# A change to a kernel

A Trainium2 kernel in raw Bass. Each change is traced through the code before it is run; then its result is given, and at the end why.

## The inputs

From the reference program:

~~~python
D_MODEL = 1024
BATCH = 1
SEQ = 512
DEPTH = 1
POOL_WINDOWS = (2, 4, 8, 16)
N_POOL_GROUPS = len(POOL_WINDOWS)
POOL_GROUP_DIM = D_MODEL // 8
POOL_WIDTH = N_POOL_GROUPS * POOL_GROUP_DIM
SSD_WIDTH = D_MODEL
SSD_HEAD_DIM = 64
SSD_HEADS = SSD_WIDTH // SSD_HEAD_DIM
SSD_GROUPS = 2
HEADS_PER_GROUP = SSD_HEADS // SSD_GROUPS
SSD_STATE = 128
SSD_CONV = 4
SSD_CHUNK = 128
CONV_DIM = SSD_WIDTH + 2 * SSD_GROUPS * SSD_STATE
MIX_WIDTH = POOL_WIDTH + SSD_WIDTH
IN_PROJ_DIM = POOL_WIDTH + SSD_WIDTH + CONV_DIM + SSD_HEADS
PEER_HEADS = 8
PEER_TOPK = 16
N_KEYS = 128
N_EXPERTS = N_KEYS * N_KEYS
D_KEY = 256
PEER_BLOCK = 128
N_MOD = 6
EPS = 1e-6
N_META = 16
CHUNK = 64
N_PAD = CHUNK - N_META
GLA_HEADS = 4
GLA_DK = 128
GLA_DV = 256
GLA_KEY = GLA_HEADS * GLA_DK
GLA_VAL = GLA_HEADS * GLA_DV
GATE_RANK = 16
GATE_TAU = 16.0
SSM_WIDTH = D_MODEL
SSM_GROUP = 16
SSM_GROUPS = SSM_WIDTH // SSM_GROUP
SSM_STATE = 64
D_FF = 4 * D_MODEL
Q_END = GLA_KEY
def setup_inputs(seed=0):
    out = dict(first_inputs(seed))
    for name, value in second_inputs(seed + 1).items():
        if name != "x":
            out[name + "_2"] = value
    return out
def setup_inputs(seed=0):
    import zlib
    import numpy as np
    out = dict(_drawn_inputs(seed))
    spreads = {}
    factors = {'norm_mix': 4.142,
     'norm_ffn': 4.466,
     'pool_b': 7.705,
     'conv_b': 4.951,
     'ssd_norm': 5.695,
     'a_re_2': 8.0,
     'b_re_2': 3.555,
     'b_im_2': 3.54,
     'c_re_2': 3.595,
     'c_im_2': 3.537,
     'b_glu_2': 4.681}
    for name, (base, spread) in spreads.items():
        noise = np.random.default_rng([zlib.crc32(name.encode()), seed]).standard_normal(out[name].shape)
        drawn = base * np.exp(spread * noise) if base else spread * noise
        out[name] = __import__('jax').numpy.asarray(drawn.astype(out[name].dtype))
    for name, factor in factors.items():
        out[name] = (out[name] * factor).astype(out[name].dtype)
    return out
~~~

## The kernel

This version passes the check below. Parts that the changes do not touch are left out, as marked.

~~~python
import numpy as np
from contextlib import ExitStack, contextmanager
import concourse.bass as bass
# ... lines 4 to 9 stand in the diff
AX = mybir.AxisListType
P = 128
D, T = 1024, 512
KT = D // P
EPS = 1e-6
POOL_G = 4
HEADS, HD = 16, 64
CH = 128
NCH = T // CH
PH, TOPK, NKEY = 8, 16, 128
SLOTS = PH * TOPK
META = 16
T2 = T + META
GLH, DV = 4, 256
GC = 64
GCH = [(0, META)] + [(META + GC * c, GC) for c in range(T // GC)]
S5G, S5H, S5N = 64, 16, 64
SB = 8
NB = T2 // SB
NBM = META // SB
NBT = NB - NBM
GP = P // S5H
T0 = P
TD = T - T0
DT = TD // P
EA = 48
ED = NKEY - EA
GCHUNK = 32
NGC = TD // GCHUNK
NGATH = 5
SPB = 8
NSPARSE = 2 * SLOTS
CONST = {}
_at = 0
for _n, _w in [("ident", P), ("causal", P), ("ones", P), ("swap", P), ("iota", P), ("iota16", 16), ("mask64", T2),
               ("mask128", T), ("invcnt", POOL_G * 16), ("cidx", NB), ("cmask", NB), ("kk", SB + 1), ("sgn", 1),
               ("nsgn", 1)]:
    CONST[_n] = (_at, _w)
    _at += _w
NCONST = _at
PAR = {}
_at = 0
for _n, _w in [("norm_mix", 8), ("norm_ffn", 8), ("norm_final", 8), ("ssd_norm", 8), ("b_ada", 48), ("pool_b", 4),
               ("pool_scale", 4), ("conv_w", 48), ("conv_b", 12), ("d_skip", 8), ("g_mix_pre", 8), ("g_mix_post", 8),
               ("g_ffn_pre", 8), ("g_ffn_post", 8), ("gla_norm", 8), ("b_gate", 4), ("d_skip_2", 8), ("b_glu", 16)]:
    PAR[_n] = (_at, _w)
    _at += _w
NPAR = _at
TWO_PI = 2.0 * np.pi
MAGIC = 12582912.0
C1 = 6.28125
C2 = float(np.float32(TWO_PI - 6.28125))
PI_IN = 3.1415925
STAGES = {
    "in": (24, 8, 1, T), "out": (8, 12, 1, T), "query": (16, 8, 1, T),
    "in2q": (4, 8, 1, T), "in2": (20, 8, 1, T2), "z": (8, 8, 1, T), "r": (8, 8, 1, T), "zs": (8, 8, 1, T), "ogla": (8, 8, 1, T),
    "glu": (16, 8, 1, T), "out2": (8, 8, 1, T), "ff1a": (16, 8, 1, T), "ff2a": (8, 8, 2, T), "ff1b": (16, 8, 1, T),
    "ff2b": (8, 8, 2, T),
}
SPLIT = ("in2q", "in2", "z", "r", "zs", "ogla", "glu", "out2", "ff1a", "ff2a", "ff1b", "ff2b")
NSLOT, SLOT = 4, 2048
SHARED = {
    "act_events": [("cact", 1), ("sq1", 1), ("rt1", 1), ("dt_raw", 1), ("conv_out", 12), ("dt_e", 1), ("eacs", 1),
                   ("cdec", 1), ("dte", 3), ("btok", 2), ("dec_e", 16), ("sq2", 1), ("rt2", 1), ("sq3", 1), ("rt3", 1),
                   ("rt5", 1), ("rt4", 1), ("alow", 2), ("ln_e", 1), ("ge1", 1),
                   ("ge2", 1), ("ge3", 1), ("ge4", 1), ("sq6", 4), ("rt6", 4), ("gs", 8),
                   ("rt7", 1), ("e2_set", 1), ("rt9", 1)],
    "act_1": [("sc_set", 16)],
    "act_2": [("gate_e", 1)],
    "act_3": [("slots_T", 3)],
    "act_4": [("vtok", 9), ("s5_S", 8)],
    "act_5": [("o_set", 8), ("s5_y", 8)],
    "pe_events": [("ss1", 1), ("dt_mm", 1), ("btok_mm", 2), ("cb_mm", 2), ("xs_mm", 8), ("st_mm", 6),
                  ("ss2", 1), ("pool_mm", 4), ("ss3", 1), ("ss5", 1), ("ss4", 1), ("alow_mm", 1), ("gate_mm", 4),
                  ("ss6", 4), ("ss7", 1), ("ss8", 1), ("ss9", 1)],
    "pe_1": [("row_mm", 16), ("sc_mm", 4), ("gla_tr", 9)],
    "pe_2": [("diag_mm", 16), ("slots_mm", 1), ("gla_sc", 8)],
    "pe_3": [("yoff_mm", 6), ("e_u", 128), ("gla_o", 8), ("s5_Smm", 8)],
    "pe_4": [("yt_mm", 8), ("e_y", 128), ("gla_st", 8), ("s5_Zmm", 16)],
    "pe_5": [("acol_mm", 1), ("s5_ymm", 8)],
# ... lines 90 to 119 left out
FREE = "free"
class Turn:
# ... lines 122 to 124 left out
    def do(self, ins, sem=None):
        if sem == FREE:
            return
        sem = sem or self.own
        later, sem = sem[0] == "~", sem.lstrip("~")
        ins.then_inc(self.sems[sem], 1)
        if self.i is None:
            self.base[sem] = self.base.get(sem, 0) + 1
            if later:
                return
            self.eng.wait_ge(self.sems[sem], self.sems.base(sem) + self.base[sem])
        else:
            self.k[sem] = self.k.get(sem, 0) + 1
            if later:
                return
            self.eng.wait_ge(self.sems[sem], self.i * self.per[sem] + (self.sems.base(sem) + self.base.get(sem, 0) + self.k[sem]))
# ... lines 141 to 151 left out
def build(nc, io):
    ctx = ExitStack()
    with ctx:
# ... lines 155 to 158 left out
        at = (nc.sbuf_base + 31) // 32 * 32
        A = nc.alloc_sbuf_tensor_at("arena", [P, ARENA], F32, offset=at)
# ... lines 161 to 171 left out
        X = NSLOT * SLOT
        XW = KT * T2
        H = X + XW
        R0 = H + XW
        def reg(off, n, parts=P):
            return A[0:parts, off:off + n]
        parts_r = {}
        def as_r(off, n, size, use="e"):
            for o in range(off, off + n, size):
                parts_r[use, o] = (size, nc.alloc_sbuf_tensor_at(f"{use}_r{o}", [P, size], F32R, offset=at + 4 * o))
        def rr(off, n, use="e"):
            o = max(o for w, o in parts_r if w == use and o <= off)
            assert off + n <= o + parts_r[use, o][0]
            return parts_r[use, o][1][:, off - o:off - o + n]
        def con(name, parts=P):
            a, w = CONST[name]
            return cst[0:parts, a:a + w]
        def pr(name, j=None):
            a, w = PAR[name]
            return par[:, a:a + w] if j is None else par[:, a + j:a + j + 1]
        def bank(b, w=512, parts=P):
            return PS[0:parts, b * 512:b * 512 + w]
        def pair(b, parts=P):
            return PS[0:parts, b * 1024:(b + 1) * 1024].rearrange("p (h x) -> p h x", h=2)[:, :, 0:T2 // 2]
        def halves(ap):
            return ap.rearrange("p (h x) -> p h x", h=2)
        def toks(off, n=KT):
            return reg(off, n * T2).rearrange("p (k t) -> p k t", k=n)[:, :, META:T2]
        def tok1(off):
            return reg(off + META, T)
        def bc(ap, shape):
            return ap.broadcast_to(shape)
        ident = con("ident")
        ones = con("ones")
        causal = con("causal")
        XRAW = R0
        XRW = 4 + T
        CONV = XRAW + 12 * XRW
        Z = CONV + 12 * T
        YMIX = Z + 8 * T
        POOLU = YMIX + 12 * T
        PUW = 16 + T
        PTMP = POOLU + 4 * PUW
        SEL = PTMP + 2 * PUW
        XDTE = SEL + 2048
        CBM = XDTE + 3072
        assert CBM + 1024 <= ARENA
        XDT = XRAW
        MB_ = XRAW + 4096
        PWT = CBM + 1024
        assert PWT + 512 <= ARENA
        YTOK = POOLU
        HST = H
        BTOK = H + 3072
        ADA = POOLU
        CACT = YMIX
        DTB = YMIX + 4 * T
        HHI, HLO = R0, R0 + KT * TD
        DHI, UHI = HLO + KT * TD, HLO + KT * TD + 2048
        ACTB = UHI + 2048
        QT = ACTB
        KEYS = QT + 16 * T
        SC = KEYS + 2048
        assert SC + 4 * 2048 == ACTB + EA * TD
        CAND = ACTB + EA * TD
        OH = CAND + 2048
        assert OH + 2048 <= ARENA
        IDXD, IDXU, GSP, DOT, WSP = (X + 128 * n for n in range(5))
        I1T, I2T, GT = (X + 640 + TD * n for n in range(3))
        WB = X + 640
        HS = WB + 4 * TD
        PV = HS + 1024
        PUI = PV + 256
        PIF = PUI + 256
        TV = PIF + 256
        TU = TV + 128
        TF = TU + 3 * 128
        SELX = TF + 2 * 128
        STG = CAND, PV + 1152
        assert STG[1] + 4096 <= R0 and SELX + 4 * 384 <= R0
        GB = 2
        OA, OB = UHI, UHI + GB * 512
        GATH = PV
        assert GATH + NGATH * 1024 <= R0
# ... lines 256 to 261 stand in the diff
        wh = lambda b: WB + 2 * TD * b + TD
        for o_, n_, size_ in ((HHI, 2 * KT * TD, TD), (DHI, 4096, 1024), (WB, 4 * TD, TD)):
            as_r(o_, n_, size_)
        for s_ in range(NSLOT):
            as_r(RING + s_ * SLOT, 1024, 1024)
        PROJ = R0
        PQ, PK, PVV, PU = (PROJ + T2 * n for n in (0, 4, 8, 16))
        XN = H
        XH1, QIN, KIN, PZG, RR = (PROJ + T2 * n for n in (24, 32, 36, 40, 48))
        KTOK = PROJ + 56 * T2
        VTOK, ST, SM = KTOK + 512, KTOK + 1536, KTOK + 2560
        DEC = SM + 256
        assert DEC + 36 <= ARENA
        LA, DD, EE, GUP = RR, RR + 4 * T2, KTOK, PZG
        WAH, WAL, SQM = PZG + 512, PZG + 640, PZG + 768
        YACC, SQ5, SQ4 = RR, XN, QIN
        assert YACC + KT * T <= YS and SQ4 + KT * T <= GUP and XRES + KT * T <= SQ4
        for o_ in (WAH, WAL):
            as_r(o_, P, P, "w")
        PZS, XH2, LAN = QIN, RR, KTOK
        UALL, YALL, Y8 = PU, PROJ, XN
        WW, CS, SSB, S2, MSK = (X + n for n in (0, 1024, 2080, 3136, 3664))
        assert MSK + 528 <= X + XW
        OTOK = SSB
        TT_, V8, YSB, UT = (PROJ + n for n in (0, 1024, 2048, 3072))
        assert UT + 2 * T2 <= PVV
        S5P = R0
        S5A = S5P + 4096
        DT5, AR5, TH5, PH5, MG1, SN1, CS1, FR, FI = (S5A + 192 + 64 * n for n in range(9))
        LR = S5A + 192 + 576
        LI, LMG = LR + 576, LR + 1152
        T5 = LR + 1728
        ANG = T5 + 1056
        BBP = ANG + 1056
        VT = BBP + 256
        assert VT + 1152 <= UHI + 2048
        TAB = POOLU
        WT, V9A, V9B, WWD, KALL, CSD = (TAB + n for n in (0, 1152, 2304, 3456, 5504, 7552))
        assert CSD + 2 * 1056 <= ARENA
        FF, FFH = R0, R0 + 16 * T2
        ff = lambda m: (m % 4) * 4 * T2 + m // 4 * T2
        MO = R0 + 32 * T2
        XH3 = R0 + 40 * T2
        SQ, E2 = R0 + 48 * T2, R0 + 56 * T2
        for o_, size_, use_ in ((XN, T2, "l"), (XH3, T2, "l"), (XH1, T2, "p"), (XH2, T2, "p"), (PVV, T2, "p"),
                                (PU, T2, "p"), (PZG, T2, "p"), (FF, 4 * T2, "f")):
            as_r(o_, 32 * T2 if use_ == "f" else XW, size_, use_)
        for s_ in range(NSLOT):
            as_r(RING + s_ * SLOT + 1024, 1024, 1024, "l")
        MO2 = R0
        acol = small[:, 0:64]
        dtcol = small[:, 64:128]
        aend = small[:, 128:192]
        cdec = small[:, 192:256]
        eacs = small[:, 256:320]
        dtecol = small[:, 320:336]
        mag8 = small[:, 256:320]
        g_sq, g_mid = gsc[:, 8:16], mod[:, 0:8]
        def wslot(s, kt, mcols=P):
            return reg(RING + s * SLOT, kt * mcols).rearrange("p (k m) -> p k m", k=kt)
        units, tiles, arr = {}, {}, {}
        u = t = 0
        a = [0] * NSLOT
        for name, (nt, kt, parts, w) in STAGES.items():
            units[name], tiles[name], arr[name] = u, t, list(a)
            u += nt * parts
            t += nt
            a = [x + nt * parts // NSLOT for x in a]
        su, SPLITS = {}, 0
        for name in SPLIT:
            su[name] = SPLITS
            SPLITS += STAGES[name][0] * STAGES[name][2]
        def hi_lo(q):
            return RING + 2 * (q % 2) * SLOT + 1024, RING + (2 * (q % 2) + 1) * SLOT + 1024
        def load_split(sp, names):
            for name in names:
                nt, kt, parts, w = STAGES[name]
                src = io["w_" + name]
                begun = name == "glu"
                first = su[name] == 0
# ... lines 342 to 352 left out
        def split_products(pe, name, rhs):
            nt, kt, parts, w = STAGES[name]
            with pe.Fori(0, nt // 4) as i:
                for j in range(4):
                    for p in range(parts):
# ... lines 358 to 362 left out
                        for k in range(kt):
                            xh, xl = rhs(p * kt + k)
                            for n, (w_, x_) in enumerate(((hi, xh), (hi, xl), (lo, xh))):
                                for h, (c0, cw) in enumerate([(META, T)] if w == T else [(0, T2 // 2), (T2 // 2, T2 // 2)]):
# ... lines 367 to 403 left out
        def stage_products(pe, name, rhs):
            nt, kt, parts, w = STAGES[name]
            cols = [(0, w)] if w <= 512 else [(0, w // 2), (w // 2, w // 2)]
            with pe.Fori(0, nt // 4) as i:
                for j in range(4):
                    for p in range(parts):
# ... lines 410 to 414 left out
                        for k in range(kt):
                            for h, (c0, cw) in enumerate(cols):
# ... lines 417 to 458 left out
        def _(sp):
# ... lines 460 to 570 left out
            sp.dma_start(A[:, X:X + XW].rearrange("p (k t) -> p k t", k=KT)[:, :, META:T2],
                         io["spill"].rearrange("p (k t) -> p k t", k=KT)).then_inc(S["x_back"], 16)
            load_split(sp, ("glu", "out2", "ff1a", "ff2a", "ff1b", "ff2b"))
            for k in range(KT):
                sp.wait_ge(S["h_end"], S.base("h_end") + k + 1)
                sp.dma_start(io["out"][k * P:(k + 1) * P, :], tok1(X + k * T2)).then_inc(S["stored"], 16)
            sp.wait_ge(S["stored"], S.base("stored") + 16 * KT)
        @block.gpsimd
        def _(pool):
# ... lines 580 to 586 left out
            pool.dma_start(reg(X, KT * T).rearrange("p (k t) -> p k t", k=KT), io["xT"].rearrange("(k p) t -> p k t", p=P))\
# ... lines 588 to 619 left out
            pool.dma_start(io["spill"], reg(X, KT * T)).then_inc(S["spilled"], 16)
# ... lines 621 to 631 left out
            for g in range(NSPARSE):
# ... lines 633 to 636 left out
                pool.indirect_dma_start(reg(GATH + g % NGATH * 1024, 1024), None,
                                        rows_d if kind == "d" else rows_u,
                                        bass.IndirectOffsetOnAxis(reg(at_, 1).bitcast(U32), 0))\
# ... lines 640 to 642 left out
            pool.dma_start(A[:, X:X + XW].rearrange("p (k t) -> p k t", k=KT)[:, :, 0:META],
# ... lines 644 to 660 left out
            pool.dma_start(io["spill"].rearrange("p (k t) -> p k t", k=KT),
                           A[:, X:X + XW].rearrange("p (k t) -> p k t", k=KT)[:, :, META:T2]).then_inc(S["x_spilled"], 16)
            lows(4, SPLITS - 4)
        @block.scalar
        def _(act):
# ... lines 666 to 676 left out
            act_(reg(H, KT * T), reg(X, KT * T), ACT.Square, "sq1")
# ... lines 678 to 748 left out
            act_(reg(H, KT * T), reg(X, KT * T), ACT.Square, "sq3")
# ... lines 750 to 795 left out
            for n, at_ in enumerate((I1T, I2T, GT)):
# ... lines 797 to 825 left out
            act_(tick[:, 7:8], con("sgn"), ACT.Sqrt, bias=1.0)
# ... lines 827 to 830 left out
            act_(reg(SQM, KT * META).rearrange("p (k t) -> p k t", k=KT),
                 reg(X, XW).rearrange("p (k t) -> p k t", k=KT)[:, :, 0:META], ACT.Square, "~sqm")
# ... lines 833 to 969 left out
            for k in range(KT):
                wait("h_mid", k + 1)
                act_(rr(XH3 + k * T2 + META, T, "l"), tok1(X + k * T2), ACT.Identity, "~hn_hi", scale=pr("g_ffn_pre", k))
                act_(tok1(SQ + k * T2), tok1(X + k * T2), ACT.Square, "~sq8")
# ... lines 974 to 1003 left out
        def _(pe):
# ... lines 1005 to 1013 left out
            def sumsq(src, n, w, out, sem, start=True):
                cols = [(0, w)] if w <= 512 else [(0, w // 2), (w // 2, w // 2)]
                for h, (c0, cw) in enumerate(cols):
# ... lines 1017 to 1145 left out
            def down_unit(raw, hi, b):
                for k in range(KT):
                    for n, (a_, b_) in enumerate(((hi, HHI), (hi, HLO), (raw, HHI))):
# ... lines 1149 to 1152 left out
            def up_unit(b, hi, lo, first=False, final=False):
                for tt_ in range(DT):
                    for n, (w__, x__) in enumerate(((wh(b), hi), (wa(b), hi), (wh(b), lo))):
# ... lines 1156 to 1224 left out
            def q_tile(v):
# ... lines 1226 to 1228 left out
                for k in range(KT):
                    if v == 0:
                        w_("xn_split", k + 1)
                    for n, (w__, x_) in enumerate(((hi, xh1(k)), (hi, xl(k)), (lo, xh1(k)))):
# ... lines 1233 to 1245 left out
            for h in range(2):
                for k in range(KT):
                    for n, (w__, x_) in enumerate(((WAH, xh1(k)), (WAH, xl(k)), (WAL, xh1(k)))):
# ... lines 1249 to 1263 left out
            def half_unit(name, v, hf, rhs):
# ... lines 1265 to 1268 left out
                for k in range(4 * hf, 4 * hf + 4):
                    xh, xl_ = rhs(k)
                    for n, (w__, x_) in enumerate(((hi, xh), (hi, xl_), (lo, xh))):
# ... lines 1272 to 1327 left out
            swap = con("swap")
# ... lines 1329 to 1389 left out
            def split_tile(name, t, rhs, ready=None):
                parts = STAGES[name][2]
                for p in range(parts):
# ... lines 1393 to 1399 left out
                    for k in range(KT):
# ... lines 1401 to 1403 left out
                        for n, (w__, x_) in enumerate(((hi, xh), (hi, xl_), (lo, xh))):
# ... lines 1405 to 1420 left out
            for n, half in enumerate("ab"):
# ... lines 1422 to 1438 left out
        def _(dve):
# ... lines 1440 to 1442 left out
            def tt(out, a, b, op, sem=None):
                do(v.tensor_tensor(out, a, b, op), sem)
# ... lines 1445 to 1449 left out
            def three(off, a, b=None):
                return reg(off, a * b).rearrange("p (a b) -> p a b", a=a)
# ... lines 1452 to 1474 left out
            def modulated(out, src, shift0, sem):
                for k in range(KT):
                    stt(reg(out + k * T, T), reg(src + k * T, T), gsc[:, k:k + 1], RS[:, 0:T], ALU.mult, ALU.mult,
                        FREE if k % 2 == 0 else None)
# ... lines 1479 to 1483 left out
            modulated(H, X, 0, "h_ready")
# ... lines 1485 to 1533 left out
            do(v.tensor_tensor_scan(dacs, con("mask128", 16), dtx, 0.0, ALU.mult, ALU.add), "acs")
            ends = dacs.rearrange("p (c l) -> p c l", c=NCH)[:, :, CH - 1:CH].rearrange("p c o -> p (c o)")
            tt(small[0:16, 0:64].rearrange("p (h c) -> p h c", h=16),
               bc(cst[0:16, 0:16].unsqueeze(2), [16, 16, NCH]), bc(ends.unsqueeze(1), [16, 16, NCH]), ALU.mult, "aend_x")
            wait("acol_mm", 1)
            do(v.tensor_copy(small[:, 0:192], bank(6)[:, 0:192]), "acol_set")
            def cols(ap16, w):
                return bc(ap16.unsqueeze(2), [P, ap16.shape[1], w])
# ... lines 1542 to 1554 left out
            for g in range(2):
                wait("cb_mm", g + 1)
                tt(three(CBM + g * 512, 4, P), bank(2 + g).rearrange("p (c l) -> p c l", c=4),
                   bc(causal.unsqueeze(1), [P, 4, P]), ALU.mult, "~cbm")
# ... lines 1559 to 1574 left out
            for g in range(2):
                for h in range(8 * g, 8 * g + 9):
                    if h < 8 * g + 8:
# ... lines 1578 to 1581 left out
                        tt(m, bank(h % 2).rearrange("p (c l) -> p c l", c=4),
                           bc(ac3[:, :, h:h + 1], [P, 4, P]), ALU.subtract, "~seg")
# ... lines 1584 to 1637 left out
            kk = bc(con("kk").unsqueeze(1), [P, S5G, SB + 1])
            t3 = lambda off: three(off, S5G, SB + 1)
            tt(t3(LMG), kk, bc(r(AR5).unsqueeze(2), [P, S5G, SB + 1]), ALU.mult)
            tt(t3(LI), kk, bc(r(TH5).unsqueeze(2), [P, S5G, SB + 1]), ALU.mult)
# ... lines 1642 to 1664 left out
            tt(reg(LI, 576), reg(LI, 576), reg(LMG, 576), ALU.mult)
            PB, QB, PC, QC = (S5P + 1024 * n for n in range(4))
            b3 = lambda off: three(off, S5G, S5H)
            f3 = lambda off: bc(r(off).unsqueeze(2), [P, S5G, S5H])
            ts(reg(QB, 1024), reg(QB, 1024), con("sgn"), None, ALU.mult)
            ts(reg(PC, 1024), reg(PC, 1024), con("nsgn"), None, ALU.mult)
            ts(reg(QC, 1024), reg(QC, 1024), -1.0, None, ALU.mult)
            tt(b3(WT), b3(PB), f3(FI), ALU.mult)
            tt(b3(V9A), b3(QB), f3(FI), ALU.mult)
            tt(b3(PB), b3(PB), f3(FR), ALU.mult)
            tt(b3(QB), b3(QB), f3(FR), ALU.mult)
            tt(reg(PB, 1024), reg(PB, 1024), reg(V9A, 1024), ALU.add)
            tt(reg(QB, 1024), reg(QB, 1024), reg(WT, 1024), ALU.subtract)
            def outer(out, l, b, n, sem=None):
                tt(out, bc(l[:, :, 0:n].unsqueeze(3), [P, GP, n, S5H]), bc(b.unsqueeze(2), [P, GP, n, S5H]), ALU.mult, sem)
            def part(u, off, n):
                return reg(off + n * u, n).rearrange("p (g h) -> p g h", g=GP)
            def gsh(off, n):
                return reg(off, n * P).rearrange("p (g s h) -> p g s h", g=GP, s=n)
            def s5_WT(u):
                tmp = (V9A, V9B)[u % 2]
                if u:
                    wait("s5_Wmm", u)
                if u >= 2:
                    wait("s5_Kmm", u - 1)
                    wait(f"s5_st{u % 2}", 64 * (u // 2))
                outer(gsh(WT, SB), part(u, LR, 72), part(u, PB, 128), SB, FREE)
                outer(gsh(tmp, SB), part(u, LI, 72), part(u, QB, 128), SB)
                tt(reg(WT, 1024), reg(WT, 1024), reg(tmp, 1024), ALU.add, "s5_WT")
            def s5_tables(u):
                v9 = (V9A, V9B)[u % 2]
                outer(gsh(v9, SB + 1), part(u, LR, 72), part(u, PC, 128), SB + 1, FREE)
                do(v.tensor_copy(reg(BBP + u % 2 * P, P), reg(PB + u * P, P)), FREE)
                outer(gsh(VT, SB + 1), part(u, LI, 72), part(u, QC, 128), SB + 1)
                tt(reg(v9, 1152), reg(v9, 1152), reg(VT, 1152), ALU.add, "~s5_V9")
                if u:
                    wait("s5_cs", 2 * u)
                tt(three(ANG + 528, GP, NB), bc(con("cidx").unsqueeze(1), [P, GP, NB]),
                   bc(reg(PH5 + u * GP, GP).unsqueeze(2), [P, GP, NB]), ALU.mult)
                ts(reg(ANG, 528), reg(ANG + 528, 528), np.pi / 2, None, ALU.add)
                reduced(reg(ANG, 1056), reg(T5, 1056), 1056, "s5_ang")
            def out_tile(n):
                wait("unit_done", units["out"] + n + 1)
                x_ = reg(X + n * T, T)
                stt(x_, bank(2 * (n % 4)), mod[:, 16 + n:17 + n], x_, ALU.mult, ALU.add,
                    "~bank_free" if n < 7 else "bank_free")
            ev(tn, "out", 0)
            for n in range(4):
                out_tile(n)
            s5_WT(0)
            s5_tables(0)
            out_tile(4)
            out_tile(5)
            s5_WT(1)
            s5_tables(1)
            out_tile(6)
            out_tile(7)
            do(v.memset(tick[:, 4:5], 0.0), "x1_ready")
            stt(gsc[:, 0:8], mod[:, 32:40], 1.0, pr("norm_ffn"), ALU.add, ALU.mult)
            wait("rt3", 1)
            do(v.reciprocal(RS[:, 0:T], RS[:, 0:T]))
            modulated(H, X, 24, "h2_ready")
            for u in range(2, 8):
                s5_WT(u)
                s5_tables(u)
            def top16(rows, vals, idx, sem):
                def each(f, sem=None):
                    for n, s in enumerate(rows):
                        v0, v1 = reg(vals + n * 16, 8), reg(vals + n * 16 + 8, 8)
                        u0, u1 = (reg(idx + n * 16 + m, 8).bitcast(U32) for m in (0, 8))
                        do(f(s, v0, v1, u0, u1), sem if n == len(rows) - 1 else FREE)
                each(lambda s, v0, v1, u0, u1: v.max(v0, s))
                each(lambda s, v0, v1, u0, u1: v.max_index(u0, v0, s))
                each(lambda s, v0, v1, u0, u1: v.match_replace(s, v0, s, -3.0e38))
                each(lambda s, v0, v1, u0, u1: v.max(v1, s))
                each(lambda s, v0, v1, u0, u1: v.max_index(u1, v1, s), sem)
            for k in range(KT):
                do(v.tensor_copy(rr(HHI + k * TD, TD), reg(H + k * T + T0, TD)), FREE if k < KT - 1 else None)
            for k in range(KT):
                tt(rr(HLO + k * TD, TD), reg(H + k * T + T0, TD), rr(HHI + k * TD, TD).bitcast(F32), ALU.subtract,
# ... lines 1745 to 1758 stand in the diff
                top16([reg(CAND + h * 256, 256) for h in range(PH)], TV, TU, None)
                tv3 = three(TV, PH, 16)
                tt(sg[2].rearrange("p (h k) -> p h k", h=PH), tv3, bc(tv3[:, :, 0:1], [P, PH, 16]), ALU.subtract,
                   "gate_x" if i == 3 else FREE)
                tu = reg(TU, 128).bitcast(U32)
# ... lines 1764 to 1775 stand in the diff
            do(v.tensor_reduce(gsum, g4, AX.X, ALU.add))
            do(v.reciprocal(small[:, 0:32], small[:, 0:32]))
            tt(g4, g4, bc(gsum.unsqueeze(3), [P, 4, PH, TOPK]), ALU.mult, "sel")
            i1s, i2s = reg(SELX, 128), reg(SELX + 128, 128)
            stt(reg(TF, 128), i1s, float(NKEY), i2s, ALU.mult, ALU.add, FREE)
            stt(reg(TF + 128, 128), i2s, float(NKEY), i1s, ALU.mult, ALU.add)
            do(v.tensor_copy(reg(IDXD, 256).bitcast(U32), reg(TF, 256)), "idx")
            do(v.tensor_copy(reg(GSP, 128), reg(SELX + 256, 128)))
            wait("slots_T", 3)
            with tn.loop(TD // 4 // GB, b_hot=GB) as i:
                for u_ in range(GB):
                    wait("g_mm", i * GB + (u_ + 1))
                    tt(three(OA + u_ * 512, 4, P), bc(con("iota").unsqueeze(1), [P, 4, P]),
                       bc(A[:, bass.ds(i * (4 * GB) + (I1T + 4 * u_), 4)].unsqueeze(2), [P, 4, P]), ALU.is_equal, FREE)
                    for t in range(4):
                        ts(reg(OB + u_ * 512 + t * P, P), con("iota"), A[:, bass.ds(i * (4 * GB) + (I2T + 4 * u_ + t), 1)],
                           A[:, bass.ds(i * (4 * GB) + (GT + 4 * u_ + t), 1)], ALU.is_equal, ALU.mult,
                           "~b_hot" if t == 3 else FREE)
            def low_d(n):
                wait("d_hi", n + 1)
                tt(rr(draw(n % NSLOT), 1024, "l"), reg(draw(n % NSLOT), 1024), rr(DHI + (n % 2) * 1024, 1024).bitcast(F32),
                   ALU.subtract, "~d_loB")
            def low_u(n):
                wait("u_hi", n + 1)
                tt(rr(uraw(n % NSLOT), 1024), reg(uraw(n % NSLOT), 1024), rr(UHI + (n % 2) * 1024, 1024).bitcast(F32),
                   ALU.subtract, "~u_lo")
            def weigh(n):
                b = n % 2
                if n % 4 == 0:
                    wait(f"g_in{n // 4 % 2}", 16 * (n // 8 + 1))
                if n >= 2:
                    wait("e_y", n - 1)
                wait("e_g", 2 + n + 1)
                a3 = reg(ACTB + n % EA * TD, TD).rearrange("p (c t) -> p c t", c=NGC)
                g3 = reg(GRING[n // 4 % 2], NGC * P).rearrange("p (c x) -> p c x", c=NGC)
                tt(reg(wa(b), TD).rearrange("p (c t) -> p c t", c=NGC), a3,
                   g3[:, :, n % 4 * GCHUNK:(n % 4 + 1) * GCHUNK], ALU.mult, "~w_x")
            def sparse_op(g):
                kind, c, x = sparse(g)
                row = reg(GATH + g % NGATH * 1024, 1024)
                n = c * SPB + x
                if kind == "u" and x == 0:
                    wait("sp_act", c + 1)
                    tt(reg(WSP + n, SPB), reg(WSP + n, SPB), reg(GSP + n, SPB), ALU.mult, "~sp_w")
                wait(f"ga{g % NGATH}", 16 * (g // NGATH + 1))
                if kind == "d":
                    wait("hs_set", 2)
                    ins = v.tensor_tensor_reduce(out=row, in0=row, in1=reg(HS, 1024), scale=1.0, scalar=0.0, op0=ALU.mult,
                                                 op1=ALU.add, accum_out=reg(DOT + n, 1))
                    do(ins, "~sp_done")
                else:
                    wait("sp_w", c + 1)
                    if x:
                        wait("sp_done", g)
                    elif n:
                        wait("sp_done", block_end("u", c - 1))
                    stt(reg(YS, 1024), row, reg(WSP + n, 1), reg(YS, 1024), ALU.mult, ALU.add, "~sp_done")
            wait("g_stored0", 16 * (NGC // 2))
            do(v.memset(reg(YS, 1024), 0.0))
            low_d(EA)
            low_u(0)
            for q in range(-1, NKEY):
                if q + 1 < NKEY:
                    n = q + 1
                    weigh(n)
                    if 0 <= q and EA + 1 + q < NKEY:
                        low_d(EA + 1 + q)
                    wait("w_x", 2 * n + 1)
                    do(v.tensor_copy(rr(wh(n % 2), TD), reg(wa(n % 2), TD)), "~w_x")
                    if q >= 0:
                        low_u(n)
                    wait("w_x", 2 * n + 2)
                    tt(rr(wa(n % 2), TD), reg(wa(n % 2), TD), rr(wh(n % 2), TD).bitcast(F32), ALU.subtract, "~e_w")
                if q >= 0:
                    for g in range(sparse_from(q), sparse_from(q + 1)):
                        sparse_op(g)
            wait("sp_done", NSPARSE)
            do(v.memset(tick[:, 6:7], 0.0), "ysum")
            wait("unspilled", 16)
            for k in range(KT):
# ... lines 1856 to 1861 left out
            xm, xn3 = (reg(o_, XW).rearrange("p (k t) -> p k t", k=KT)[:, :, 0:META] for o_ in (X, XN))
            tt(xn3, xm, bc(RS[:, 0:META].unsqueeze(1), [P, KT, META]), ALU.mult)
            tt(xn3, xn3, bc(pr("g_mix_pre").unsqueeze(2), [P, KT, META]), ALU.mult)
# ... lines 1865 to 1878 left out
            for k in range(KT):
                stt(tok1(X + k * T2), reg(YACC + k * T, T), pr("norm_final", k), reg(SQ4, T), ALU.mult, ALU.mult,
                    "~x2_ready" if k < 7 else "x2_ready")
            def norm2(src, gname, sem, rt, c0, out=XN):
                wait(rt, 1)
                do(v.reciprocal(RS[:, c0:T2], RS[:, c0:T2]))
                for k in range(KT):
                    stt(reg(out + k * T2 + c0, T2 - c0), reg(src + k * T2 + c0, T2 - c0), pr(gname, k), RS[:, c0:T2],
                        ALU.mult, ALU.mult, ("~" + sem if k < 7 else sem) if sem else (FREE if k < 7 else None))
            def in_parts(src, hi, sem, use="p", use_hi="l", before=None, c0=META):
                n = T2 - c0
                for k in range(KT):
                    do(v.tensor_copy(rr(hi + k * T2 + c0, n, use_hi), reg(src + k * T2 + c0, n)), FREE if k < 7 else None)
                if before:
                    wait(before, 1)
                for k in range(KT):
                    tt(rr(src + k * T2 + c0, n, use), reg(src + k * T2 + c0, n),
                       rr(hi + k * T2 + c0, n, use_hi).bitcast(F32), ALU.subtract, FREE if k < 7 else sem)
            for h in range(GLH):
                wait("gate_mm", h + 1)
                b = 5 if h % 2 == 0 else 1
                ts(reg(LA + h * T2, 264), bank(b, 264), pr("b_gate", h), None, ALU.add, sem=FREE)
# ... lines 1901 to 1906 left out
            for h in range(GLH):
                do(v.tensor_tensor_scan(reg(DD + h * T2, T2), con("mask64"), reg(LA + h * T2, T2), 0.0, ALU.mult, ALU.add))
# ... lines 1909 to 1911 left out
            for h in range(GLH):
                dh = d4[:, h, META:T2].rearrange("p (c l) -> p c l", l=GC)
                lh = l4[:, h, META:T2].rearrange("p (c l) -> p c l", l=GC)
                tt(lh, dh, bc(dh[:, :, GC // 2:GC // 2 + 1], [P, 8, GC]), ALU.subtract, "gd" if h == 3 else None)
# ... lines 1916 to 1924 left out
            for h in range(GLH):
                dh = d4[:, h, META:T2].rearrange("p (c l) -> p c l", l=GC)
                lh = l4[:, h, META:T2].rearrange("p (c l) -> p c l", l=GC)
                tt(lh, bc(dh[:, :, GC - 1:GC], [P, 8, GC]), dh, ALU.subtract)
                do(v.tensor_copy(dec[:, h, 1:9].unsqueeze(2), dh[:, :, GC - 1:GC]))
            tt(l4[:, :, 0:META], bc(d4[:, :, META - 1:META], [P, GLH, META]), d4[:, :, 0:META], ALU.subtract)
# ... lines 1931 to 1935 left out
            for c, (t0, L) in enumerate(GCH):
                wait("gla_tr", c + 1)
                do(v.tensor_copy(reg(KTOK, 512, L), bank(2)[0:L]), "ktok")
                if c:
                    wait("gla_sc", c)
                    tt(reg(SM, 256, L).rearrange("p (h l) -> p h l", h=4),
                       PS[0:L, 2560:2816].rearrange("p (h l) -> p h l", h=4),
                       bc(causal[0:L, 0:L].unsqueeze(1), [L, 4, L]), ALU.mult, "sm")
# ... lines 1944 to 1954 left out
            def norm_o(s):
# ... lines 1956 to 1959 left out
                if s in (6, 7):
                    for m in range(4 * (s - 6), 4 * (s - 6) + 4):
                        o = tok1(PVV + m * T2)
                        stt(o, o, pr("gla_norm", m), reg(LAN + m // 2 * T, T), ALU.mult, ALU.mult, FREE if m % 4 < 3 else None)
                if s in (8, 9):
                    if s == 8:
                        wait("bank_free", 4 + tiles["r"] + 8)
                    for m in range(4 * (s - 8), 4 * (s - 8) + 4):
                        o = tok1(PVV + m * T2)
                        tt(o, o, tok1(RR + m * T2), ALU.mult, FREE if m % 4 < 3 else None)
                if s == 10:
                    for k in range(KT):
                        do(v.tensor_copy(rr(XH2 + k * T2 + META, T, "p"), tok1(PVV + k * T2)), FREE if k < 7 else None)
                if s in (11, 12):
                    for k in range(4 * (s - 11), 4 * (s - 11) + 4):
                        tt(rr(PVV + k * T2 + META, T, "p"), tok1(PVV + k * T2), rr(XH2 + k * T2 + META, T, "p").bitcast(F32),
                           ALU.subtract, "o_split" if k == 7 else FREE)
            def s5_mask(u):
                tt(three(MSK, GP, NB), bc(con("cmask").unsqueeze(1), [P, GP, NB]),
                   bc(mag8[:, u * GP:(u + 1) * GP].unsqueeze(2), [P, GP, NB]), ALU.mult)
            def s5_scan(u):
# ... lines 1981 to 1983 left out
                tt(ss, ss, reg(CS, 528), ALU.mult, FREE)
# ... lines 1985 to 1987 left out
            def s5_states(u):
                ss = reg(SSB + u % 2 * 528, 528)
                wait("s5_Zmm", 2 * u + 2)
                tt(ss, reg(S2, 528), reg(CS, 528), ALU.mult, FREE)
# ... lines 1992 to 2040 left out
            def hn_low(k):
                wait("hn_hi", k + 1)
                stt(rr(XN + k * T2 + META, T, "l"), tok1(X + k * T2), pr("g_ffn_pre", k),
# ... lines 2044 to 2048 left out
            for k in range(KT):
# ... lines 2050 to 2052 left out
                x = tok1(X + k * T2)
# ... lines 2054 to 2074 left out
            for k in range(KT):
# ... lines 2076 to 2078 left out
                x = tok1(X + k * T2)
                tt(x, x, tok1(MO + k * T2), ALU.add, "~h_end")
def constants():
# ... lines 2082 to 2095 left out
    put("iota16", np.arange(16)[None, :])
# ... lines 2097 to 2172 left out
    io = {n: nc.dram_tensor(f"in_{n}", a.shape, F32, kind="ExternalInput").ap() for n, a in arr.items()}
# ... lines 2174 to 2176 left out
        io[n] = nc.dram_tensor(f"scratch_{n}", shape, F32, kind="Internal").ap()
# ... lines 2178 to 2180 left out
~~~

## The check

Each version is built for the chip and then run in the instruction-level simulator with its race detector on. The run must end, and the outputs must be finite and agree with the reference within bounds. A version can fail by a data race, a semaphore race, a deadlock, NaN or inf, wrong values, a read of memory that it has not written, or a refusal by the build. The simulator fills memory that was never written with NaN and refuses most reads of bytes that still belong to an earlier tile.

## Change 1, to the kernel above

~~~diff
--- before.py
+++ after.py
@@ -4,6 +4,7 @@
 from concourse import mybir
 F32 = mybir.dt.float32
 F32R = mybir.dt.float32r
+BF16 = mybir.dt.bfloat16
 U32 = mybir.dt.uint32
 ALU = mybir.AluOpType
 ACT = mybir.ActivationFunctionType
@@ -256,6 +257,8 @@
         GRING = CAND, CAND + NGC * P
         YS = CAND + 2 * NGC * P
         YTOKS, XRES = DHI, ACTB
+        oh16, tf16, ix16, io16 = (nc.alloc_sbuf_tensor_at(f"look_{n}", [P, w_], BF16, offset=at + 4 * (OH + o_))
+                                  for n, w_, o_ in (("oh", 2048, 0), ("tf", 256, 1024), ("ix", 256, 1152), ("io", 128, 1280)))
         draw = lambda r: RING + r * SLOT + 1024
         uraw = lambda r: RING + r * SLOT
         wa = lambda b: WB + 2 * TD * b
@@ -1745,14 +1748,16 @@
                    "hsplit" if k == KT - 1 else FREE)
             wait("spilled", 16)
             V4 = reg(PV, 256).rearrange("p (h x k) -> p h x k", h=PH, x=2)
-            I4 = reg(PIF, 256).rearrange("p (h x k) -> p h x k", h=PH, x=2)
-            oh = three(OH, PH * TOPK, TOPK)
-            oh4 = reg(OH, 2048).rearrange("p (h k r) -> p h k r", h=PH, k=TOPK)
+            oh = oh16[:, :].rearrange("p (k r h) -> p k r h", k=TOPK, r=TOPK)
             for i in range(4):
                 sg = reg(SELX + i * 384, 128), reg(SELX + i * 384 + 128, 128), reg(SELX + i * 384 + 256, 128)
                 wait("sc_set", i * 4 + 4)
                 top16([reg(SC + i * 2048 + hh * P, P) for hh in range(16)], PV, PUI, "sc_free")
-                do(v.tensor_copy(reg(PIF, 256), reg(PUI, 256).bitcast(U32)))
+                if i == 0:
+                    do(v.tensor_copy(io16[:, :].rearrange("p (r h) -> p r h", r=TOPK),
+                                     bc(con("iota16").unsqueeze(2), [P, TOPK, PH])))
+                do(v.tensor_copy(ix16[:, :].rearrange("p (x r h) -> p h x r", x=2, r=TOPK),
+                                 reg(PUI, 256).bitcast(U32).rearrange("p (h x r) -> p h x r", h=PH, x=2)))
                 tt(reg(CAND, 2048).rearrange("p (h a b) -> p h a b", h=PH, a=16),
                    bc(V4[:, :, 0, :].unsqueeze(3), [P, PH, 16, 16]), bc(V4[:, :, 1, :].unsqueeze(2), [P, PH, 16, 16]),
                    ALU.add)
@@ -1764,12 +1769,18 @@
                 tr, tc_ = reg(TU + 128, 128).bitcast(U32), reg(TU + 256, 128).bitcast(U32)
                 do(v.tensor_scalar(tr, tu, 4, None, ALU.logical_shift_right), FREE)
                 do(v.tensor_scalar(tc_, tu, 15, None, ALU.bitwise_and))
-                do(v.tensor_copy(reg(TF, 256), reg(TU + 128, 256).bitcast(U32)))
+                for x, t_ in enumerate((tr, tc_)):
+                    do(v.tensor_copy(tf16[:, x * 128:(x + 1) * 128].rearrange("p (k h) -> p h k", k=TOPK),
+                                     t_.rearrange("p (h k) -> p h k", h=PH)), FREE if x == 0 else None)
                 for x in range(2):
-                    tt(oh, bc(con("iota16").unsqueeze(1), [P, PH * TOPK, TOPK]),
-                       bc(reg(TF + x * 128, 128).unsqueeze(2), [P, PH * TOPK, TOPK]), ALU.is_equal)
-                    tt(oh4, oh4, bc(I4[:, :, x, :].unsqueeze(2), [P, PH, TOPK, TOPK]), ALU.mult)
-                    do(v.tensor_reduce(sg[x], oh, AX.X, ALU.add))
+                    tf = tf16[:, x * 128:(x + 1) * 128].rearrange("p (k h) -> p k h", k=TOPK)
+                    ix = ix16[:, x * 128:(x + 1) * 128].rearrange("p (r h) -> p r h", r=TOPK)
+                    tt(oh, bc(io16[:, :].rearrange("p (r h) -> p r h", r=TOPK).unsqueeze(1), [P, TOPK, TOPK, PH]),
+                       bc(tf.unsqueeze(2), [P, TOPK, TOPK, PH]), ALU.is_equal)
+                    tt(oh, oh, bc(ix.unsqueeze(1), [P, TOPK, TOPK, PH]), ALU.mult)
+                    for n in (8, 4, 2):
+                        tt(oh[:, :, 0:n, :], oh[:, :, 0:n, :], oh[:, :, n:2 * n, :], ALU.add)
+                    tt(sg[x].rearrange("p (h k) -> p k h", h=PH), oh[:, :, 0, :], oh[:, :, 1, :], ALU.add)
             wait("gate_e", 1)
             g4 = reg(SELX, 4 * 384).rearrange("p (b x) -> p b x", b=4)[:, :, 256:384].rearrange("p b (h k) -> p b h k", h=PH)
             gsum = small[:, 0:32].rearrange("p (b h) -> p b h", b=4)
~~~

### Trace

1. Hunks in order.
 - Adds the name `BF16`.
 - Adds four bf16 tensors over the arena at word `OH`: `oh16` (2048 elements, words 0..1024), `tf16` (256, words 1024..1152), `ix16` (256, words 1152..1280) and `io16` (128, words 1280..1344).
 - Drops `I4`, `oh4` and the copy into `PIF`. `oh` becomes a (k r h) view. `io16` is written at `i == 0`, and `ix16` on every trip.
 - Drops the copy into `TF` and writes `tf16` with two copies. The one-hot, multiply and `tensor_reduce` become a one-hot, a multiply and four halving adds into `sg[x]`.
 - No semaphore name changes. No PSUM is touched.

2. Space and alignment. 2048 bf16 take 4096 bytes, or 1024 words, which ends where `tf16` starts. 256 bf16 take 128 words: 1024 to 1152, then 1152 to 1280. 128 bf16 take 64 words, to 1344. The old `oh` held 2048 words, and `assert OH + 2048 <= ARENA` still stands, so all four lie inside and are disjoint. The offset `at + 4 * (OH + o_)` has the form `as_r` uses, and is a multiple of 4.

3. Does another live buffer share these words? With `TD` = 384, `ACTB` = R0 + 6144 + 4096 = R0 + 10240. `CAND` = R0 + 10240 + 18432 = R0 + 28672, and `OH` = R0 + 30720. `TAB` = `POOLU` = R0 + 6192 + 6144 + 4096 + 6144 = R0 + 22576, so `CSD` = R0 + 30128 and runs to R0 + 32240. The small tensors (R0 + 31744 to 32064) therefore lie where the S5 tables stood. The old `oh` covered these words too, but its first write came later in the trip than the new `ix16` and `io16` writes. Could a wait that protected `CSD` lie between the two places? The printed lines between are the `CAND` add, `top16` over `CAND`, the `sg[2]` subtract, the shift, the and, and the copies. Each either uses `FREE` or waits on its own increment; `"gate_x"` is used only at `i == 3`, as an increment with its own wait. No other engine's semaphore is awaited there. The last foreign waits, `wait("spilled", 16)` and `wait("sc_set", 4)`, precede both the old and the new first write. The move crosses no edge, so what orders the `CSD` stores orders the new writes equally.

4. Does `io16`, written once, survive to `i == 3`? The loop writes `SC` (ends at `CAND`), `PV`, `PUI`, `CAND` (2048 words, ends exactly at `OH`), `TV`, `TU`, `SELX`, `oh16`, `ix16` and `tf16`. None reaches `OH + 1280`. `STG[0]`, `GRING` and `YS` do cover it. Of these, the printed `YS` memset follows the loop, behind `g_stored0`; the gate-table staging consumes the one-hots made after `"sel"`. `sc_set` fills `SC` by its layout. No printed write falls between trips.

5. Layouts, trip `i` = 0. `top16` stores row hh = 2h + x at `PUI + 16 * hh`, so (h x r) is its order, matching `V4`. The `ix16` destination "(x r h) -> h x r" and the source are both [128, 8, 2, 16]. The x slice is 128 elements in (r h). The second `top16` puts head h at `TU + 16h`, so `tr` and `tc_` are (h k); the destination "(k h) -> h k" is [128, 8, 16]. x = 0 takes the row rank `tr`, x = 1 the column rank `tc_`, agreeing with the `CAND` grid, where a*16 + b pairs x = 0 with a.

6. One-hot. `io16` as [128, 1, 16, 8] broadcasts over k; `tf` as [128, 16, 1, 8] broadcasts over r; the output is [128, 16, 16, 8], 2048 elements. Every operand has three free dims, the rank the Trainium skill's Vector-engine scalar page gives the two-tensor layout, "three 3-D patterns". Multiplying by `ix` [128, 1, 16, 8] leaves, for each (k, h), only the index at the chosen r.

7. The halving. n = 8 adds r 8..15 into 0..7; n = 4 adds 4..7 into 0..3; n = 2 adds 2..3 into 0..1; the last line adds r = 1 to r = 0. All 16 terms are covered. Output and first input are the same pattern, the second input is disjoint, so no lane overwrites a value another still needs. `sg[x]` viewed as (h k) -> k h is [128, 16, 8], as are `oh[:, :, 0, :]` and `oh[:, :, 1, :]`, so `sg[x]` keeps its (h k) order.

8. Does bf16 lose a value? Ranks are 0..15 and key indices at most 127; both fit eight significant bits. A one-hot is 0 or 1, and each sum has one nonzero term, so every addition is exact. The Vector page gives fp32 computation inside, and `sg` is fp32. `TF` later holds 128 * i1 + i2 in fp32. No bf16 `tensor_reduce` is left that a low-precision check would meet; the sums are `tensor_tensor` adds.

9. Same-engine ordering. The skill warns that the DRAIN does not make a read after write safe on this engine. `tc_` waits on itself after the `FREE` shift, so `tr`, issued earlier, is finished before the copies read it, given the strict FIFO. The x = 0 `tf16` copy is `FREE`, the x = 1 copy waits, then both are read. The `io16`, `ix16`, one-hot, multiply and each halving call default to a wait. Rewriting `oh` for x = 1 follows the wait of the last add, and rewriting `ix16` next trip likewise.

10. Removed readers and counts. `PIF` has no later printed reader. `TF` is written by `stt(reg(TF, 128)` and its partner before the `IDXD` copy reads 256 words. Removed instructions carried only the engine's own increments, and `Turn.do` counts those as it emits them, so the extra increments (6 more per trip, plus one) stay consistent. All operands are SBUF from partition 0, so no quadrant mismatch arises. The mixed u32 to bf16 copy has the form of the old u32 to fp32 one.

11. Weighing. The riskiest access is the early write of `ix16` and `io16` over the old `CSD` words; it closes because `wait("sc_set", i * 4 + 4)` precedes it and no foreign wait stood between it and the old write. Shapes, exactness and own-semaphore waits all hold. The forecast is a pass, with a small remainder for builder rules not visible.

Verdict before the run: it passes the check (chance of passing: 90 in 100).

### Result

The version passed the check. It also gave the right result on a Trainium2 chip.

## Why change 1 passed

A near version read memory that it had not written, or went out of bounds:

~~~text
RuntimeError: Attempt to read data for sbuf tensor arena_49 (id: 6) accessed memory that's potentially conflicting with
  - look_io_53 (line 260, 
~~~

From that version to this one:

~~~diff
--- before.py
+++ after.py
@@ -1750,9 +1750,11 @@
             V4 = reg(PV, 256).rearrange("p (h x k) -> p h x k", h=PH, x=2)
             oh = oh16[:, :].rearrange("p (k r h) -> p k r h", k=TOPK, r=TOPK)
-            do(v.tensor_copy(io16[:, :].rearrange("p (r h) -> p r h", r=TOPK), bc(con("iota16").unsqueeze(2), [P, TOPK, PH])))
             for i in range(4):
                 sg = reg(SELX + i * 384, 128), reg(SELX + i * 384 + 128, 128), reg(SELX + i * 384 + 256, 128)
                 wait("sc_set", i * 4 + 4)
                 top16([reg(SC + i * 2048 + hh * P, P) for hh in range(16)], PV, PUI, "sc_free")
+                if i == 0:
+                    do(v.tensor_copy(io16[:, :].rearrange("p (r h) -> p r h", r=TOPK),
+                                     bc(con("iota16").unsqueeze(2), [P, TOPK, PH])))
                 do(v.tensor_copy(ix16[:, :].rearrange("p (x r h) -> p h x r", x=2, r=TOPK),
                                  reg(PUI, 256).bitcast(U32).rearrange("p (h x r) -> p h x r", h=PH, x=2)))
~~~

The easiest place to break was the first write of `io16`. It sits at `OH + 1280`, R0 + 32000 to R0 + 32064, inside the `CSD` words R0 + 30128 to R0 + 32240 that the S5 tables used earlier. These are two names for the same arena bytes, so only waits separate them.

The near version differs only in making that copy before the loop, after `wait("spilled", 16)` and ahead of any `sc_set` wait. Its run stopped because a read through `arena` met bytes held by `look_io`. The message names no table or reading instruction; an S5 table read in `CSD` is the likely one.

In this version the copy stands under `if i == 0:` after `wait("sc_set", i * 4 + 4)` and the first `top16`. The old `oh` and the new `ix16` are also written only behind that wait. No wait on another engine stood between the new place and the old first write of `oh`, so no protection was lost. How `sc_set` follows the table reads lies in lines left out; the pair of runs shows that the later place suffices.

The deciding rule, from the code's offsets and the message, is that aliased bytes may be written only after their last old read. The values hold too: ranks to 15 and indices to 127 are exact in bf16, and each sum has one nonzero term.

The trace in hindsight. The forecast was right. Step 3 decided it: it found the `CSD` overlap and checked that no wait on another engine lay between the new first writes and the old one. Step 11 named that same access.

Step 4 is false in "`STG[0]`, `GRING` and `YS` do cover it". `GRING` runs from `CAND` for 2 * 12 * 128 = 3072 words and ends at R0 + 31744; `io16` starts at R0 + 32000. Only `STG[0]` and `YS` reach it.

Step 3 rested on the passing kernel's order, since the producers of `sc_set` are left out; step 4 rested on unseen lines for the staging and for how `SC` is filled. The result settles the builder doubt in step 11.

To carry over. When a table set once is placed over reused arena words, check that its first write stands behind the wait that guarded the buffer it replaces, not merely before its first reader.
